# A change to a kernel

A Trainium2 kernel in Tile for eight cores. Each change is traced through the code before it is run; then its result is given, and at the end why.

## The inputs

From the reference program:

~~~python
D_MODEL = 1024
BATCH = 1
SEQ = 256
DEPTH = 2
ATTN_HEADS = 8
HEAD_DIM = 64
ATTN_WIDTH = ATTN_HEADS * HEAD_DIM
CONV_GROUPS = 8
CONV_WIDTH = D_MODEL - ATTN_WIDTH
CONV_KERNEL = 31
MIX_IN = 3 * ATTN_WIDTH + 2 * CONV_WIDTH
ROPE_THETA = 10000.0
MOBA_BLOCK = 256
MOBA_TOPK = 3
MOBA_Q_CHUNK = 32
PEER_HEADS = 8
PEER_NKEYS = 128
PEER_EXPERTS = PEER_NKEYS * PEER_NKEYS
PEER_QDIM = 256
PEER_HALF = PEER_QDIM // 2
PEER_TOPK = 16
PEER_TOK_CHUNK = 128
DEEPNORM_ALPHA = (2 * DEPTH) ** 0.25
DEEPNORM_BETA = (8 * DEPTH) ** -0.25
LN_EPS = 1e-5
kernel_name = "hymba_moba_conformer_peer_deepnorm"
_drawn_inputs = setup_float32
def setup_float32(seed: int = 0) -> dict:
    key = jax.random.key(0)
    ks = jax.random.split(key, 16)
    f32 = jnp.float32
    x = jax.random.normal(ks[0], (BATCH, SEQ, D_MODEL), f32)
    col_scale = jnp.concatenate([
        jnp.ones((2 * ATTN_WIDTH,), f32),
        jnp.full((ATTN_WIDTH,), DEEPNORM_BETA, f32),
        jnp.ones((2 * CONV_WIDTH,), f32)])
    w_in = jax.random.normal(ks[1], (DEPTH, D_MODEL, MIX_IN), f32) * D_MODEL ** -0.5 * col_scale
    conv_w = jax.random.normal(ks[2], (DEPTH, CONV_KERNEL, CONV_WIDTH), f32) * CONV_KERNEL ** -0.5
    conv_b = 0.01 * jax.random.normal(ks[3], (DEPTH, CONV_WIDTH), f32)
    conv_ln_g = 1.0 + 0.01 * jax.random.normal(ks[4], (DEPTH, CONV_WIDTH), f32)
    conv_ln_b = 0.01 * jax.random.normal(ks[5], (DEPTH, CONV_WIDTH), f32)
    w_out = jax.random.normal(ks[6], (DEPTH, D_MODEL, D_MODEL), f32) * D_MODEL ** -0.5 * DEEPNORM_BETA
    ln1_g = 1.0 + 0.01 * jax.random.normal(ks[7], (DEPTH, D_MODEL), f32)
    ln1_b = 0.01 * jax.random.normal(ks[8], (DEPTH, D_MODEL), f32)
    peer_wq = jax.random.normal(ks[9], (DEPTH, D_MODEL, PEER_HEADS * PEER_QDIM), f32) * D_MODEL ** -0.5
    peer_keys = jax.random.normal(ks[10], (DEPTH, PEER_HEADS, 2, PEER_NKEYS, PEER_HALF), f32) * PEER_HALF ** -0.5
    peer_u = jax.random.normal(ks[11], (DEPTH, PEER_EXPERTS, D_MODEL), f32) * D_MODEL ** -0.5
    peer_v = jax.random.normal(ks[12], (DEPTH, PEER_EXPERTS, D_MODEL), f32) * DEEPNORM_BETA
    ln2_g = 1.0 + 0.01 * jax.random.normal(ks[13], (DEPTH, D_MODEL), f32)
    ln2_b = 0.01 * jax.random.normal(ks[14], (DEPTH, D_MODEL), f32)
    return {"x": x, "w_in": w_in, "conv_w": conv_w, "conv_b": conv_b,
            "conv_ln_g": conv_ln_g, "conv_ln_b": conv_ln_b, "w_out": w_out,
            "ln1_g": ln1_g, "ln1_b": ln1_b, "peer_wq": peer_wq, "peer_keys": peer_keys,
            "peer_u": peer_u, "peer_v": peer_v, "ln2_g": ln2_g, "ln2_b": ln2_b}
def setup_float32(seed=0):
    import zlib
    import numpy as np
    out = dict(_drawn_inputs(seed))
    spreads = {}
    factors = {'conv_b': 2.841, 'conv_ln_g': 3.419, 'conv_ln_b': 3.476}
    for name, (base, spread) in spreads.items():
        noise = np.random.default_rng([zlib.crc32(name.encode()), seed]).standard_normal(out[name].shape)
        drawn = base * np.exp(spread * noise) if base else spread * noise
        out[name] = __import__('jax').numpy.asarray(drawn.astype(out[name].dtype))
    for name, factor in factors.items():
        out[name] = (out[name] * factor).astype(out[name].dtype)
    return out
def setup_inputs():
    return {k: jnp.asarray(v).astype(jnp.bfloat16) for k, v in setup_float32(0).items()}
~~~

## The kernel

This version passes the check below. Parts that the changes do not touch are left out, as marked.

~~~python
import contextlib
import numpy as np
import concourse.bass as bass
from concourse import mybir
from concourse.masks import make_causal_mask, make_identity
F32 = mybir.dt.float32
BF16 = mybir.dt.bfloat16
F16 = mybir.dt.float16
I32 = mybir.dt.int32
ALU = mybir.AluOpType
ACTF = mybir.ActivationFunctionType
AX = mybir.AxisListType
P = 128
NC = 8
T = 256
TL = 32
KD = 8
# ... lines 18 to 30 left out
def _rope_tables():
# ... lines 32 to 37 left out
    tab = np.zeros((P, 2, T), np.float32)
# ... lines 39 to 41 left out
def kernel(tc, ins, outs):
    nc = tc.nc
    V, S, G, PE, SP = nc.vector, nc.scalar, nc.gpsimd, nc.tensor, nc.sync
    out = outs[0]
    x_in = ins["x"]
    w_in, w_out = ins["w_in"], ins["w_out"]
    SYNC = mybir.DependencyInfo(mybir.DependencyClass.Sync, mybir.DependencyReason.DATA)
    es = contextlib.ExitStack()
    with es:
        pool = lambda name, bufs: es.enter_context(tc.sbuf_pool(name=name, bufs=bufs))
        cst = pool("cst", 1)
        xch = pool("xch", 1)
        wk = pool("wk", 1)
        wk2 = pool("wk2", 2)
# ... lines 56 to 78 stand in the diff
        vpid = V.partition_id()
        def load_win(l):
            w = wk.tile([P, KD, 576], BF16, name="w_in_t")
            src = w_in[l].rearrange("(k p) c -> p k c", p=P)
            def one(j, c0):
                return lambda: SP.dma_start(out=w[:, :, c0:c0 + 64], in_=src[:, :, bass.ds(pid * 64 + 512 * j, 64)])
            return w, [one(j, c0) for j, c0 in ((4, 384), (3, 256), (0, 0), (1, 64), (2, 512))]
        def prep_win(w, part):
            if part == 0:
                V.tensor_copy(out=w[:, :, 448:512], in_=w[:, :, 384:448])
                V.tensor_copy(out=w[:, :, 320:384], in_=w[:, :, 256:320])
                return
            src = w[:, :, 0:128].rearrange("p k (g h d) -> p k g h d", g=2, h=2)
            dst = w[:, :, 128:256].rearrange("p k (g h d) -> p k g h d", g=2, h=2)
            for h in range(2):
                for g in range(2):
                    V.tensor_copy(out=dst[:, :, g, h, :], in_=src[:, :, g, 1 - h, :])
# ... lines 96 to 106 stand in the diff
        S.preload_act_table_set("natural_log_exp_and_others")
        LQ = []
        def fill(n, inst=None):
            for i in range(n):
                if not LQ:
                    return
                d = LQ.pop(0)()
                if i == 0 and inst is not None:
# ... lines 115 to 124 stand in the diff
            ky_t[l] = ky = wk.tile([P, 2, P], BF16, name="ky")
            src = ins["peer_wq"][l].rearrange("(k p) c -> p k c", p=P)
            LQ.append(lambda: SP.dma_start(out=ky[:], in_=ins["peer_keys"][l, 0].rearrange("c k d -> k c d")))
            LQ.append(lambda: SP.dma_start(out=t[:, 0:4], in_=src[:, 0:4]))
            LQ.append(lambda: SP.dma_start(out=t[:, 4:8], in_=src[:, 4:8]))
        def q_u(l, a, b):
            def one(e):
                def f():
                    t = p_unat.tile([P, 1024], BF16, name="un")
                    us[l].append(t)
                    return SP.dma_start(out=t[:], in_=ins["peer_u"][l, e * P:(e + 1) * P, :])
                return f
            LQ.extend(one(e) for e in range(a, b))
        def q_v(l):
            def one(e):
                def f():
                    t = p_v.tile([P, 1024], BF16, name="vt")
                    vs[l].append(t)
                    return SP.dma_start(out=t[:], in_=ins["peer_v"][l, e * P:(e + 1) * P, :])
                return f
            LQ.extend(one(e) for e in range(16))
        ident = cst.tile([P, P], BF16, name="ident")
# ... lines 147 to 172 stand in the diff
                k = 2 * k2 + kk
                for a in range(2):
                    PE.transpose(tp[:, kk, a * P:(a + 1) * P], x_sb[:, a, k * P:(k + 1) * P], ident[:])
# ... lines 176 to 192 stand in the diff
        G.iota(iota_2[:], pattern=[[1, P], [0, 2]], base=0, channel_multiplier=0,
               allow_small_or_imprecise_dtypes=True)
        iota_i = cst.tile([P, 16, 16], BF16, name="iota_i")
        G.iota(iota_i[:], pattern=[[1, 16], [0, 16]], base=0, channel_multiplier=0,
               allow_small_or_imprecise_dtypes=True)
        blocks = ((0, 1, 0, 16, 0), (1, 16, 0, 1, 16), (1, 4, 1, 8, 31), (4, 8, 1, 3, 52))
        io = cst.tile([P, 60], I32, name="io")
        for a0, a1, b0, b1, o in blocks:
# ... lines 201 to 212 stand in the diff
        def bc_t(ap, n):
# ... lines 214 to 230 stand in the diff
            V.tensor_copy(out=hb[:], in_=h[:])
            st = ps.tile([P, 2, TL], F32, name="st", tag="ps")
            for k in range(KD):
# ... lines 234 to 253 stand in the diff
            sem_i[0] += 1
            inc = cc.remote_dma_broadcast_einops(dst, src, remote_sem=sem, **kw)
# ... lines 256 to 307 stand in the diff
                V.tensor_copy(out=xk[:, k:k + 4, :].rearrange("p k (r t) -> p k r t", r=NC),
                              in_=src[:, :, k:k + 4, :].rearrange("p r k t -> p k r t"))
            return xk
# ... lines 311 to 317 stand in the diff
            def proj(c0, n=P):
                t = ps.tile([P, T], F32, name="pj", tag="ps")
                for k in range(KD):
                    m = PE.matmul(t[:], lhsT=w[:, k, c0:c0 + n], rhs=xT[:, :, k, :], start=k == 0, stop=k == KD - 1)
                return t, m
            g_ps, m_g = proj(384)
            eg = wk.tile([P, T], F32, name="eg")
            S.activation(out=eg[:], in_=g_ps[:], func=ACTF.Exp, scale=-1.0)
# ... lines 326 to 332 stand in the diff
            qk_ps, _ = proj(0)
            r1 = wk.tile([P, T], F32, name="r1")
            V.tensor_tensor(out=r1[:], in0=qk_ps[:], in1=rope[:, 0, :], op=ALU.mult)
            sw_ps, _ = proj(128)
            cv = ps.tile([P, T], F32, name="cv", tag="ps")
            for j in range(16):
                m_cv = PE.matmul(cv[:], lhsT=D[:, j, :], rhs=U[:, 2 * j:2 * j + T], start=j == 0, stop=j == 15)
            if l == 1:
                fill(6, m_g)
            r2 = wk.tile([P, T], F32, name="r2")
            V.tensor_tensor(out=r2[:], in0=sw_ps[:], in1=rope[:, 1, :], op=ALU.mult)
            qk = wk.tile([P, T], BF16, name="qk")
            V.tensor_tensor(out=qk[:], in0=r1[:], in1=r2[:], op=ALU.add)
            kk_ = wk.tile([64, T], BF16, name="kk_")
            V.tensor_copy(out=kk_[:], in_=qk[64:128, :])
# ... lines 348 to 355 stand in the diff
                PE.matmul(s_ps[:, 0:n], lhsT=qk[0:64, a * P:(a + 1) * P], rhs=kk_[:, 0:n], start=True, stop=False)
                PE.matmul(s_ps[:, n - P:n], lhsT=ident[:], rhs=cmask[:], start=False, stop=True)
                nmx = wk2.tile([P, 1], F32, name="nmx")
                V.tensor_reduce(out=nmx[:], in_=s_ps[:, 0:n], axis=AX.X, op=ALU.max, negate=True)
                pe_ = wk2.tile([P, T], BF16, name="pe_")
                ssum = wk2.tile([P, 1], F32, name="ssum")
# ... lines 362 to 433 stand in the diff
                q_wq(1)
# ... lines 435 to 523 stand in the diff
                qT = wk2.tile([P, 3, 16], BF16, name="qT")
                V.tensor_copy(out=qT[:], in_=tq[:])
                qvs.append(qT[:].rearrange("p q (b t) -> p q b t", t=2))
                gsl.append(wk.tile([P, NC, 16, 16], BF16, name="gs", tag=f"gs{j}"))
            def onehots(j, c):
                shp = [P, 4, P, 2]
                io2 = iota_2[:].unsqueeze(1).to_broadcast(shp)
# ... lines 531 to 538 stand in the diff
                    for t in range(4):
                        b, u = 2 * hf + t // 2, t % 2
                        PE.matmul(gp[:, t, :], lhsT=ohb[:, b, :, u], rhs=oha[:, b, :, u], start=True, stop=True)
                    t0 = 8 * c + 4 * hf
# ... lines 543 to 590 stand in the diff
                    m = PE.matmul(yr[:, k, 16 * j:16 * j + 16], lhsT=yd[j][:, k * P:(k + 1) * P], rhs=selM[:],
                                  start=True, stop=True)
                    if k == 0:
# ... lines 594 to 615 stand in the diff
                    ot = ps.tile([TL, 4, P], BF16, name="ot", tag="ps")
# ... lines 617 to 621 stand in the diff
~~~

## The check

Each version is built for the chip and then run in the instruction-level simulator with its race detector on. The run must end, and the outputs must be finite and agree with the reference within bounds. A version can fail by a data race, a semaphore race, a deadlock, NaN or inf, wrong values, a read of memory that it has not written, or a refusal by the build. The simulator fills memory that was never written with NaN and refuses most reads of bytes that still belong to an earlier tile. Tile gives a tile its slot at its first write; tiles of one tag take their slots in the order in which the code first writes them, while other ready work may be reordered; a deadlock over slots is found when the kernel is built.

## Change 1, to the kernel above

~~~diff
--- before.py
+++ after.py
@@ -56,23 +56,21 @@
         p_unat = pool("unat", 4)
         p_uT = pool("uT", 16)
         p_v = pool("v", 16)
-        ps = es.enter_context(tc.psum_pool(name="ps", bufs=4))
-        psy = es.enter_context(tc.psum_pool(name="psy", bufs=4))
+        ps = es.enter_context(tc.psum_pool(name="ps", bufs=8))
         es.enter_context(tc.manual_schedule())
-        cvd = xch.tile([64, NC, TL], F16, name="cvd")
-        mx = xch.tile([P, NC, TL], F16, name="mx")
+        cvd = xch.tile([P, 4, TL], F16, name="cvd")
+        mxa = xch.tile([P, 4, TL], F16, name="mxa")
         x1d = xch.tile([P, NC, KD, TL], F16, name="x1d")
         tkd = [xch.tile([16, NC, 3, 16], BF16, name=f"tkd{j}") for j in range(2)]
         gd = [xch.tile([P, NC, 16, 16], BF16, name=f"gd{j}") for j in range(2)]
         yd = [xch.tile([P, 1024], BF16, name=f"yd{j}") for j in range(2)]
         x2d = xch.tile([P, NC, KD, TL], F16, name="x2d")
-        wo = xch.tile([P, NC, 1024], BF16, name="wo")
-        fin = wo[0:TL]
+        fin = xch.tile([P, NC, 256], BF16, name="fin")
+        wo = wk.tile([P, NC, 1024], BF16, name="wo")
         x_sb = wk.tile([P, 2, 1024], BF16, name="x_sb", tag="gs0")
         SP.dma_start(out=x_sb[:, 0, :], in_=x_in[0, 0:P, :])
         S.dma_start(out=x_sb[:, 1, :], in_=x_in[0, P:2 * P, :])
-        cprm = cst.tile([P, 2, 64], BF16, name="cprm")
-        V.memset(cprm[:], 0.0)
+        cprm = cst.tile([64, 2, 64], BF16, name="cprm")
         S.dma_start(out=cprm[0:62, 0, :], in_=ins["conv_w"].rearrange("l t c -> (l t) c"))
         S.dma_start(out=cprm[62:64, 0, :], in_=ins["conv_b"][:, :])
         pid = SP.partition_id()
@@ -96,11 +94,13 @@
         w0, wl = load_win(0)
         for f in wl:
             f()
-        prm = cst.tile([64, P], BF16, name="prm")
+        prm = cst.tile([80, P], BF16, name="prm")
         for i, n in enumerate(("ln1_g", "ln1_b", "ln2_g", "ln2_b")):
             S.dma_start(out=prm[16 * i:16 * i + 16, :], in_=ins[n].rearrange("l (k c) -> (l k) c", c=P))
-        S.dma_start(out=cprm[64:80, 0, :], in_=ins["conv_ln_g"].rearrange("l (r c) -> (l r) c", c=64))
-        S.dma_start(out=cprm[80:96, 0, :], in_=ins["conv_ln_b"].rearrange("l (r c) -> (l r) c", c=64))
+        for i, n in enumerate(("conv_ln_g", "conv_ln_b")):
+            for l in range(2):
+                S.dma_start(out=prm[64 + 8 * i + 4 * l:68 + 8 * i + 4 * l, :].rearrange("q (r p) -> q r p", p=16),
+                            in_=ins[n][l].rearrange("(r q p) -> q r p", r=NC, q=4))
         rope_d = nc.inline_tensor(_rope_tables(), name="rope_tab")
         rope = cst.tile([P, 2, T], F32, name="rope")
         S.dma_start(out=rope[:], in_=rope_d[:])
@@ -115,10 +115,11 @@
                     tc.add_manual_dep(d.ins, inst.ins.name, SYNC, reason="pace the prefetch")
         def q_wo(l):
             t = wo
-            def one(p0, c0, r):
+            def one(h, q):
                 return lambda: SP.dma_start(
-                    out=t[p0:p0 + 64, r:r + 2], in_=w_out[l, c0 + 64 * r:c0 + 64 * r + 128, :].rearrange("(r c) d -> c r d", c=64))
-            LQ.extend(one(p0, c0, r) for r in range(0, NC, 2) for p0, c0 in ((0, 512), (64, 0)))
+                    out=t[:, 4 * (1 - h) + q, :],
+                    in_=w_out[l, 512 * h:512 * h + 512, :].rearrange("(r q p) d -> q r p d", r=NC, q=4)[q])
+            LQ.extend(one(h, q) for h in (1, 0) for q in range(4))
         wq_t, ky_t, us, vs = {}, {}, {0: [], 1: []}, {0: [], 1: []}
         def q_wq(l):
             wq_t[l] = t = wk.tile([P, KD, T], BF16, name="wq")
@@ -147,26 +148,29 @@
         make_identity(nc, ident[:])
         cmask = cst.tile([P, P], BF16, name="cmask")
         make_causal_mask(nc, cmask[:], mask_val=-1e30)
-        V.tensor_copy(out=cprm[:, 1, :], in_=cprm[:, 0, :])
         i2 = cst.tile([P, P], BF16, name="i2")
-        V.tensor_copy(out=i2[:], in_=ident[:])
-        V.tensor_copy(out=i2[0:64, 64:128], in_=ident[0:64, 0:64])
-        V.tensor_copy(out=i2[64:128, 0:64], in_=ident[64:128, 64:128])
-        pt2 = ps.tile([P, 512], BF16, name="pt2", tag="ps")
-        PE.transpose(pt2[:, 0:P], cprm[:].rearrange("p d c -> p (d c)"), ident[:])
-        cpt = cst.tile([P, P], F32, name="cpt")
-        V.tensor_copy(out=cpt[:, 0:64], in_=pt2[:, 0:64])
+        G.tensor_copy(out=i2[:], in_=ident[:])
+        G.tensor_copy(out=i2[0:64, 64:128], in_=ident[0:64, 0:64])
+        G.tensor_copy(out=i2[64:128, 0:64], in_=ident[64:128, 64:128])
+        U = wk.tile([P, 30 + T], F16, name="U")
+        G.memset(U[:], 0.0)
+        cc = es.enter_context(tc.collective(
+            replica_groups=[list(range(8))],
+            shared_outs=[cvd[:], mxa[:], x1d[:], tkd[0][:], tkd[1][:], gd[0][:], gd[1][:],
+                         yd[0][:], yd[1][:], x2d[:], fin[:]], sems=20))
+        cpt = cst.tile([P, 64], F32, name="cpt")
         def build_D(l):
             w2 = cst.tile([P, 16], BF16, name=f"w2_{l}")
             V.memset(w2[:], 0.0)
             V.tensor_copy(out=w2[0:64, 0:16], in_=cpt[0:64, 31 * l:31 * l + 31:2])
             V.tensor_copy(out=w2[64:128, 0:15], in_=cpt[64:128, 31 * l + 1:31 * l + 31:2])
             D = cst.tile([P, 16, P], BF16, name="convD")
-            G.tensor_tensor(out=D[:], in0=i2[:].unsqueeze(1).to_broadcast([P, 16, P]),
-                            in1=w2[:].unsqueeze(2).to_broadcast([P, 16, P]), op=ALU.mult)
+            for eng, a, b in ((G, 0, 10), (V, 10, 16)) if l == 0 else ((G, 0, 16),):
+                eng.tensor_tensor(out=D[:, a:b], in0=i2[:].unsqueeze(1).to_broadcast([P, b - a, P]),
+                                  in1=w2[:, a:b].unsqueeze(2).to_broadcast([P, b - a, P]), op=ALU.mult)
             return D
-        D0 = build_D(0)
         xT0 = wk.tile([P, NC, KD, TL], BF16, name="xT0", tag="gs1")
+        V.tensor_copy(out=cprm[:, 1, :], in_=cprm[:, 0, :])
         for k2 in range(4):
             tp = ps.tile([P, 2, T], BF16, name="tpx", tag="ps")
             for kk in range(2):
@@ -176,17 +180,20 @@
             f = S.copy if k2 % 2 else V.tensor_copy
             f(out=xT0[:, :, 2 * k2:2 * k2 + 2, :].rearrange("p r k t -> p k r t"),
               in_=tp[:].rearrange("p k (r t) -> p k r t", r=NC))
+            if k2 == 0:
+                pt2 = ps.tile([P, 512], BF16, name="pt2", tag="ps")
+                PE.transpose(pt2[:, 0:64], cprm[:].rearrange("p d c -> p (d c)"), ident[0:64, 0:64])
+                V.tensor_copy(out=cpt[:], in_=pt2[:, 0:64])
+                D0 = build_D(0)
         prep_win(w0, 0)
         ones_d = cst.tile([P, P], BF16, name="ones_d")
         G.memset(ones_d[:], 1.0 / 1024.0)
-        ones_c = cst.tile([64, 64], BF16, name="ones_c")
+        ones_c = cst.tile([P, P], BF16, name="ones_c")
         G.memset(ones_c[:], 1.0 / 512.0)
         epst = cst.tile([P, 1], F32, name="epst")
         G.memset(epst[:], EPS)
         onet = cst.tile([P, 1], F32, name="onet")
         G.memset(onet[:], 1.0)
-        U = wk.tile([P, 30 + T], F16, name="U")
-        G.memset(U[:], 0.0)
         iota_k = cst.tile([P, P], I32, name="iota_k")
         G.iota(iota_k[:], pattern=[[1, P]], base=0, channel_multiplier=0)
         iota_2 = cst.tile([P, P, 2], BF16, name="iota_2")
@@ -201,12 +208,12 @@
             na, nb = a1 - a0, b1 - b0
             G.iota(io[:, o:o + na * nb], pattern=[[16, na], [1, nb]], base=16 * a0 + b0, channel_multiplier=0)
         selM = cst.tile([P, 16], BF16, name="selM")
-        lnp = cst.tile([P, 4, 2, KD], F32, name="lnp")
+        prt = cst.tile([P, 80], F32, name="prt")
+        lnp = prt[:, 0:64].rearrange("p (a l k) -> p a l k", a=4, l=2)
         def late_params():
             pt = ps.tile([P, 512], BF16, name="pt", tag="ps")
-            PE.transpose(pt[:, 0:64], prm[:], ident[0:64, 0:64])
-            V.tensor_copy(out=lnp[:].rearrange("p a l k -> p (a l k)"), in_=pt[:, 0:64])
-            V.tensor_copy(out=cpt[:, 64:128], in_=pt2[:, 64:128])
+            PE.transpose(pt[:, 0:80], prm[:], ident[0:80, 0:80])
+            V.tensor_copy(out=prt[:], in_=pt[:, 0:80])
             with nc.allow_low_precision("sums of one nonzero term"):
                 V.tensor_reduce(out=selM[:], in_=ident[:].rearrange("p (r t) -> p t r", r=NC), axis=AX.X, op=ALU.add)
         res = wk2.tile([P, KD, TL], F32, name="rn")
@@ -214,17 +221,23 @@
             return ap.unsqueeze(1).to_broadcast([ap.shape[0], n, TL])
         def bc_k(ap, n):
             return ap.unsqueeze(2).to_broadcast([ap.shape[0], n, TL])
-        def rstd(st, n, nm):
-            msq = wk.tile([n, TL], F32, name="msq" + nm)
-            S.activation(out=msq[:], in_=st[0:n, 0, :], func=ACTF.Square)
-            var = wk.tile([n, TL], F32, name="var" + nm)
-            V.tensor_tensor(out=var[:], in0=st[0:n, 1, :], in1=msq[:], op=ALU.subtract)
-            lv = wk.tile([n, TL], F32, name="lv" + nm)
-            S.activation(out=lv[:], in_=var[:], func=ACTF.Ln, bias=epst[0:n, 0:1])
-            rs = wk.tile([n, TL], F32, name="rs" + nm)
+        def norm(x, st, g, b, out_t, n, nm, mid=None, last=None):
+            xc = x[1]
+            msq = wk.tile([P, TL], F32, name="msq" + nm)
+            S.activation(out=msq[:], in_=st[:, 0, :], func=ACTF.Square)
+            V.tensor_tensor(out=xc[:], in0=x[0][:], in1=bc_t(st[:, 0, :], n), op=ALU.subtract)
+            var = wk.tile([P, TL], F32, name="var" + nm)
+            V.tensor_tensor(out=var[:], in0=st[:, 1, :], in1=msq[:], op=ALU.subtract)
+            V.tensor_tensor(out=xc[:], in0=xc[:], in1=bc_k(g, n), op=ALU.mult)
+            lv = wk.tile([P, TL], F32, name="lv" + nm)
+            S.activation(out=lv[:], in_=var[:], func=ACTF.Ln, bias=epst[:, 0:1])
+            rs = wk.tile([P, TL], F32, name="rs" + nm)
             S.activation(out=rs[:], in_=lv[:], func=ACTF.Exp, scale=-0.5)
-            return rs
-        def layernorm(h, l, which, dt):
+            if mid:
+                mid()
+            V.tensor_tensor(out=xc[:], in0=xc[:], in1=bc_t(rs[:], n), op=ALU.mult)
+            V.tensor_tensor(out=out_t[:], in0=xc[:], in1=bc_k(b, n), op=ALU.add)
+        def layernorm(h, l, which, dt, after_stats=None):
             sq = wk.tile([P, KD, TL], BF16, name="sq")
             S.activation(out=sq[:], in_=h[:], func=ACTF.Square)
             hb = wk.tile([P, KD, TL], BF16, name="hb")
@@ -234,20 +247,12 @@
                 PE.matmul(st[:, 0, :], lhsT=ones_d[:], rhs=hb[:, k, :], start=k == 0, stop=k == KD - 1)
             for k in range(KD):
                 PE.matmul(st[:, 1, :], lhsT=ones_d[:], rhs=sq[:, k, :], start=k == 0, stop=k == KD - 1)
-            rs = rstd(st, P, "d")
-            V.tensor_tensor(out=h[:], in0=h[:], in1=bc_t(st[:, 0, :], KD), op=ALU.subtract)
-            V.tensor_tensor(out=h[:], in0=h[:], in1=bc_k(lnp[:, 2 * which, l, :], KD), op=ALU.mult)
-            V.tensor_tensor(out=h[:], in0=h[:], in1=bc_t(rs[:], KD), op=ALU.mult)
             xb = wk.tile([P, KD, TL], dt, name="xb")
-            V.tensor_tensor(out=xb[:], in0=h[:], in1=bc_k(lnp[:, 2 * which + 1, l, :], KD), op=ALU.add)
+            norm((h, h), st, lnp[:, 2 * which, l, :], lnp[:, 2 * which + 1, l, :], xb, KD, "d")
             rn = wk2.tile([P, KD, TL], F32, name="rn")
             if not (l and which):
                 G.tensor_tensor(out=rn[:], in0=h[:], in1=bc_k(lnp[:, 2 * which + 1, l, :], KD), op=ALU.add)
             return xb, rn
-        cc = es.enter_context(tc.collective(
-            replica_groups=[list(range(8))],
-            shared_outs=[cvd[:], mx[:], x1d[:], tkd[0][:], tkd[1][:], gd[0][:], gd[1][:],
-                         yd[0][:], yd[1][:], x2d[:], wo[:]], sems=20))
         sem_i = [0]
         def exchange(dst, src, **kw):
             sem = cc.sems[sem_i[0]]
@@ -256,52 +261,63 @@
             cc.wait_inc(sem, inc, acquire=[dst])
         uTs = {0: [], 1: []}
         pend = []
-        def bg_evac():
-            for l, tp in pend:
+        def bgE(n=99):
+            while pend and n > 0:
+                l, tp = pend.pop(0)
+                n -= 1
                 uT = p_uT.tile([P, KD, P], BF16, name="uT")
                 S.copy(out=uT[:, 0:4, :], in_=tp[:, 0:4, :])
                 V.tensor_copy(out=uT[:, 4:8, :], in_=tp[:, 4:8, :])
                 uTs[l].append(uT)
-            pend.clear()
         done_u = {0: 0, 1: 0}
-        def bg(l, n):
-            bg_evac()
+        def bgT(l, n):
             for _ in range(n):
-                e = done_u[l]
-                if e >= 16 or l > 1:
+                e = done_u.get(l, 16)
+                if e >= 16:
                     return
                 done_u[l] += 1
                 while len(us[l]) <= e:
                     fill(1)
-                tp = psy.tile([P, KD, P], BF16, name="tpu", tag="yt")
+                tp = ps.tile([P, KD, P], BF16, name="tpu", tag="ps")
                 for k in range(KD):
                     PE.transpose(tp[:, k, :], us[l][e][:, k * P:(k + 1) * P], ident[:])
                 pend.append((l, tp))
         wfs = {}
-        def fold_a(l):
+        def fold_t(l):
             wq, ky = wq_t[l], ky_t[l]
-            kyT = wk.tile([P, 2, P], BF16, name="kyT")
-            tp = ps.tile([P, 2, P], BF16, name="tpk", tag="ps")
+            tpk = ps.tile([P, 2, P], BF16, name="tpk", tag="ps")
             for hf in range(2):
-                PE.transpose(tp[:, hf, :], ky[:, hf, :], ident[:])
-            V.tensor_copy(out=kyT[:], in_=tp[:])
-            wqT = wk.tile([P, 2, 1024], BF16, name="wqT")
+                PE.transpose(tpk[:, hf, :], ky[:, hf, :], ident[:])
+            tpq = []
             for hf in range(2):
                 tp = ps.tile([P, 1024], BF16, name="tpq", tag="ps")
                 for k in range(KD):
                     PE.transpose(tp[:, k * P:(k + 1) * P], wq[:, k, hf * P:(hf + 1) * P], ident[:])
-                S.copy(out=wqT[:, hf, 0:512], in_=tp[:, 0:512])
-                V.tensor_copy(out=wqT[:, hf, 512:1024], in_=tp[:, 512:1024])
+                tpq.append(tp)
+            return tpk, tpq
+        def fold_e(tpk, tpq):
+            kyT = wk.tile([P, 2, P], BF16, name="kyT")
+            wqT = wk.tile([P, 2, 1024], BF16, name="wqT")
+            for hf in range(2):
+                S.copy(out=wqT[:, hf, 0:512], in_=tpq[hf][:, 0:512])
+                V.tensor_copy(out=wqT[:, hf, 512:1024], in_=tpq[hf][:, 512:1024])
+                if hf == 0:
+                    V.tensor_copy(out=kyT[:], in_=tpk[:])
             return wqT, kyT
-        def fold_b(l, wqT, kyT):
-            wfs[l] = wf = wk.tile([P, KD, T], F16, name="wf")
+        def fold_m(wqT, kyT):
+            fps = []
             for k in range(0, KD, 2):
                 fp = ps.tile([P, 2, T], F32, name="fp", tag="ps")
                 for kk in range(2):
                     for hf in range(2):
                         PE.matmul(fp[:, kk, hf * P:(hf + 1) * P], lhsT=wqT[:, hf, (k + kk) * P:(k + kk + 1) * P],
                                   rhs=kyT[:, hf, :], start=True, stop=True)
-                (V.tensor_copy if k % 4 else S.copy)(out=wf[:, k:k + 2, :], in_=fp[:])
+                fps.append(fp)
+            return fps
+        def fold_w(l, fps):
+            wfs[l] = wf = wk.tile([P, KD, T], F16, name="wf")
+            for i, fp in enumerate(fps):
+                (V.tensor_copy if i % 2 else S.copy)(out=wf[:, 2 * i:2 * i + 2, :], in_=fp[:])
         def relay(src, dt):
             xk = wk.tile([P, KD, T], dt, name="xk")
             for k in range(0, KD, 4):
@@ -311,7 +327,7 @@
         w, D, xT = w0, D0, xT0
         q_wq(0)
         q_wo(0)
-        fill(5)
+        fill(7)
         q_u(0, 0, 16)
         for l in range(2):
             nl = l + 1
@@ -326,7 +342,8 @@
             S.activation(out=eg[:], in_=eg[:], func=ACTF.Ln, bias=onet[:, 0:1])
             S.activation(out=eg[:], in_=eg[:], func=ACTF.Exp, scale=-1.0)
             a_ps, _ = proj(256)
-            prep_win(w, 1)
+            if l == 0:
+                prep_win(w, 1)
             xk = relay(xT, BF16 if l == 0 else F16)
             V.tensor_tensor(out=U[0:64, 30:30 + T], in0=a_ps[0:64, :], in1=eg[0:64, :], op=ALU.mult)
             V.tensor_tensor(out=U[64:128, 29:29 + T], in0=a_ps[64:128, :], in1=eg[64:128, :], op=ALU.mult)
@@ -348,8 +365,8 @@
             mixc = wk.tile([64, NC, TL], F16, name="mixc")
             S.activation(out=mixc[:].rearrange("p s t -> p (s t)"), in_=cv[0:64, :], func=ACTF.Identity,
                          bias=cpt[0:64, 62 + l:63 + l])
-            exchange(cvd[:], mixc[:], rearrange="R p S c -> S p R c")
-            s_t, pe_t, ss_t, nm_t = [], [], [], []
+            exchange(cvd[:], mixc[:], rearrange="R (q p) S c -> S (R p) q c", sizes=dict(q=4, p=16))
+            pe_t, ss_t = [], []
             for a in range(2):
                 n = P * (a + 1)
                 s_ps = ps.tile([P, T], F32, name="s_ps", tag="ps")
@@ -362,72 +379,80 @@
                 S.activation(out=pe_[:, 0:n], in_=s_ps[:, 0:n], func=ACTF.Exp, bias=nmx[:, 0:1], accum_out=ssum[:, 0:1])
                 pe_t.append(pe_)
                 ss_t.append(ssum)
-            v_sb = wk.tile([P, 2, 2, 64], BF16, name="v_sb")
+            v_sb = wk.tile([P, 2, 64], BF16, name="v_sb")
             vp = ps.tile([P, 2, 64], F32, name="vps", tag="ps")
             for a in range(2):
                 for k in range(KD):
                     PE.matmul(vp[:, a, :], lhsT=xk[:, k, a * P:(a + 1) * P], rhs=w[:, k, 512:576],
                               start=k == 0, stop=k == KD - 1)
+            if l == 0:
+                late_params()
             ptps = ps.tile([P, 2, T], BF16, name="ptps", tag="ps")
             for a in range(2):
                 n = P * (a + 1)
                 rin = wk2.tile([P, 1], F32, name="rin")
                 V.reciprocal(out=rin[:], in_=ss_t[a][:])
                 V.tensor_scalar(out=pe_t[a][:, 0:n], in0=pe_t[a][:, 0:n], scalar1=rin[:, 0:1], scalar2=None, op0=ALU.mult)
+                if a == 0:
+                    V.tensor_copy(out=v_sb[:], in_=vp[:])
                 for b in range(a + 1):
                     PE.transpose(ptps[:, b, a * P:(a + 1) * P], pe_t[a][:, b * P:(b + 1) * P], ident[:])
-            V.tensor_copy(out=v_sb[:], in_=vp[:].unsqueeze(2).to_broadcast([P, 2, 2, 64]))
-            csq = wk.tile([64, NC, TL], BF16, name="csq")
+            csq = wk.tile([P, 4, TL], BF16, name="csq")
             S.activation(out=csq[:], in_=cvd[:], func=ACTF.Square)
             st = ps.tile([P, 2, TL], F32, name="stc", tag="ps")
-            for r in range(NC):
-                m_c = PE.matmul(st[0:64, 0, :], lhsT=ones_c[:], rhs=cvd[:, r, :], start=r == 0, stop=r == NC - 1)
-            fill(2 if l else 6, m_c)
-            for r in range(NC):
-                PE.matmul(st[0:64, 1, :], lhsT=ones_c[:], rhs=csq[:, r, :], start=r == 0, stop=r == NC - 1)
+            for r in range(4):
+                m_c = PE.matmul(st[:, 0, :], lhsT=ones_c[:], rhs=cvd[:, r, :], start=r == 0, stop=r == 3)
+                if r == 0:
+                    fill(2 if l else 6, m_c)
+            for r in range(4):
+                PE.matmul(st[:, 1, :], lhsT=ones_c[:], rhs=csq[:, r, :], start=r == 0, stop=r == 3)
             pT = wk.tile([P, 2, T], BF16, name="pT")
             V.tensor_copy(out=pT[:, 0, :], in_=ptps[:, 0, :])
             V.tensor_copy(out=pT[:, 1, P:T], in_=ptps[:, 1, P:T])
-            o_ps = ps.tile([P, T], F32, name="o_ps", tag="ps")
-            PE.matmul(o_ps[:, 0:T], lhsT=v_sb[:, 0].rearrange("p a c -> p (a c)"), rhs=pT[:, 0, :], start=True, stop=False)
-            PE.matmul(o_ps[:, P:T], lhsT=v_sb[:, 1].rearrange("p a c -> p (a c)"), rhs=pT[:, 1, P:T], start=False, stop=True)
-            if l == 0:
-                late_params()
-            cn = wk.tile([64, NC, TL], F32, name="cn", tag="r1")
-            rs = rstd(st, 64, "c")
-            V.tensor_tensor(out=cn[:], in0=cvd[:], in1=bc_t(st[0:64, 0, :], NC), op=ALU.subtract)
-            mixa = wk.tile([P, NC, TL], F16, name="mixa")
-            V.tensor_copy(out=mixa[64:128].rearrange("p s t -> p (s t)"), in_=o_ps[64:128, :])
-            exchange(mx[64:128], mixa[64:128], rearrange="R p S c -> S p R c")
-            if l == 0:
-                fold = fold_a(l)
-            V.tensor_tensor(out=cn[:], in0=cn[:], in1=bc_k(cpt[0:64, 64 + 8 * l:72 + 8 * l], NC), op=ALU.mult)
-            V.tensor_tensor(out=cn[:], in0=cn[:], in1=bc_t(rs[:], NC), op=ALU.mult)
-            V.tensor_tensor(out=cn[:], in0=cn[:], in1=bc_k(cpt[0:64, 80 + 8 * l:88 + 8 * l], NC), op=ALU.add)
-            ce = wk.tile([64, NC, TL], F32, name="ce", tag="r2")
+            o_ps = ps.tile([64, T], F32, name="o_ps", tag="ps")
+            PE.matmul(o_ps[:, 0:T], lhsT=v_sb[:, 0], rhs=pT[:, 0, :], start=True, stop=False)
+            PE.matmul(o_ps[:, P:T], lhsT=v_sb[:, 1], rhs=pT[:, 1, P:T], start=False, stop=True)
+            def send_attn():
+                mixa = wk.tile([64, NC, TL], F16, name="mixa")
+                V.tensor_copy(out=mixa[:].rearrange("p s t -> p (s t)"), in_=o_ps[:])
+                exchange(mxa[:], mixa[:], rearrange="R (q p) S c -> S (R p) q c", sizes=dict(q=4, p=16))
+            if l == 0:
+                fold = fold_t(0)
+            else:
+                bgT(1, 4)
+            cn = wk.tile([P, 4, TL], F32, name="cn")
+            mxc = wk.tile([P, 4, TL], F16, name="mxc")
+            norm((cvd, cn), st, prt[:, 64 + 4 * l:68 + 4 * l], prt[:, 72 + 4 * l:76 + 4 * l], cn, 4, "c", mid=send_attn)
+            ce = wk.tile([P, 4, TL], F32, name="ce")
             S.activation(out=ce[:], in_=cn[:], func=ACTF.Exp, scale=-1.0)
-            S.activation(out=ce[:], in_=ce[:], func=ACTF.Ln, bias=onet[0:64, 0:1])
+            S.activation(out=ce[:], in_=ce[:], func=ACTF.Ln, bias=onet[:, 0:1])
             S.activation(out=ce[:], in_=ce[:], func=ACTF.Exp, scale=-1.0)
-            if l == 0:
-                fold_b(l, *fold)
+            V.tensor_tensor(out=mxc[:], in0=cn[:], in1=ce[:], op=ALU.mult)
+            if l == 0:
                 V.tensor_copy(out=res[:], in_=xT0[:, bass.ds(vpid, 1), :, :].rearrange("p o k t -> p (o k) t"))
-            V.tensor_tensor(out=mx[0:64], in0=cn[:], in1=ce[:], op=ALU.mult)
-            bg(l, 2)
+                fold = fold_e(*fold)
+            else:
+                bgE(4)
             op = ps.tile([P, KD, TL], F32, name="op", tag="ps")
             for d in range(KD):
-                for r in range(NC):
-                    m_o = PE.matmul(op[:, d, :], lhsT=wo[:, r, d * P:(d + 1) * P], rhs=mx[:, r, :],
-                                    start=r == 0, stop=r == NC - 1)
-                    if d == 0 and r == 0:
+                for r in range(8):
+                    m_o = PE.matmul(op[:, d, :], lhsT=wo[:, r, d * P:(d + 1) * P],
+                                    rhs=mxc[:, r, :] if r < 4 else mxa[:, r - 4, :], start=r == 0, stop=r == 7)
+                    if d == 0 and r == 4:
                         fill(6, m_o)
-            bg(l, 0)
+            if l == 0:
+                fold = fold_m(*fold)
+            else:
+                bgT(1, 3)
             h = wk.tile([P, KD, TL], F32, name="h")
             V.scalar_tensor_tensor(out=h[:], in0=res[:], scalar=ALPHA, in1=op[:], op0=ALU.mult, op1=ALU.add)
             xb, res = layernorm(h, l, 0, F16)
             exchange(x1d[:], xb[:], repeat="R p k t -> S p R k t")
-            bg(l, 4)
-            if l == 0:
+            if l == 0:
+                fold_w(0, fold)
                 D = build_D(1)
+                bgT(0, 2)
+                bgE()
                 q_v(0)
                 w_n, wl = load_win(1)
                 LQ.extend(wl)
@@ -435,89 +460,114 @@
                 q_wo(1)
                 q_u(1, 0, 16)
                 q_v(1)
+            else:
+                bgE()
+                bgT(1, 16)
+                bgE()
             x1k = wk.tile([P, 2, KD, NC, 16], F16, name="x1k", tag="xk")
             sps = []
             for j in range(2):
-                r = V.tensor_copy(out=x1k[:, j].rearrange("p k r t -> p k r t"),
-                              in_=x1d[:].rearrange("p r k (j t) -> p j k r t", j=2)[:, j])
+                r = V.tensor_copy(out=x1k[:, j], in_=x1d[:].rearrange("p r k (j t) -> p j k r t", j=2)[:, j])
                 if j == 0:
-                    fill(9, r)
+                    fill(10, r)
                 sp = ps.tile([P, 2, P], F32, name="sp", tag="ps")
                 for k in range(KD):
                     PE.matmul(sp[:].rearrange("p h k -> p (h k)"), lhsT=x1k[:, j, k].rearrange("p r t -> p (r t)"),
                               rhs=wfs[l][:, k, :], start=k == 0, stop=k == KD - 1)
                 sps.append(sp)
-            bg(l, 4)
             H = wk.tile([P, 16, T], BF16, name="H")
-            def hpair(p):
-                while done_u[l] < 2 * p + 2 and done_u[l] < 16:
-                    bg(l, 2)
-                if len(uTs[l]) < 2 * p + 2:
-                    bg(l, 2)
-                hp = ps.tile([P, 2, T], F32, name="hp", tag="ps")
-                for ee in range(2):
-                    for k in range(KD):
-                        PE.matmul(hp[:, ee, :], lhsT=uTs[l][2 * p + ee][:, k, :], rhs=x1d[:, :, k, :],
-                                  start=k == 0, stop=k == KD - 1)
-                return lambda: S.activation(out=H[:, 2 * p:2 * p + 2, :], in_=hp[:], func=ACTF.Gelu)
+            hps = []
+            gelu_q = []
+            hold_gelu = [True]
+            def he(e):
+                if len(uTs[l]) <= e:
+                    bgT(l, 2 if done_u[l] <= e else 0)
+                    bgE()
+                if e % 2 == 0:
+                    hps.append(ps.tile([P, 2, T], F32, name="hp", tag="ps"))
+                hp = hps[-1]
+                for k in range(KD):
+                    PE.matmul(hp[:, e % 2, :], lhsT=uTs[l][e][:, k, :], rhs=x1d[:, :, k, :],
+                              start=k == 0, stop=k == KD - 1)
+                if e % 2:
+                    gelu_q.append((hp, e - 1))
+                if not hold_gelu[0]:
+                    flush_gelu()
+            def flush_gelu():
+                while gelu_q:
+                    hp, e = gelu_q.pop(0)
+                    S.activation(out=H[:, e:e + 2, :], in_=hp[:], func=ACTF.Gelu)
             def topk(j):
                 sk = wk2.tile([P, 2, P], F32, name="sk")
                 V.scalar_tensor_tensor(out=sk[:].bitcast(I32), in0=sps[j][:].bitcast(I32),
                                        scalar=-128, in1=iota_k[:].unsqueeze(1).to_broadcast([P, 2, P]),
                                        op0=ALU.bitwise_and, op1=ALU.bitwise_or)
+                yield
                 M = wk2.tile([P, 2, 16], F32, name="M")
                 sk2 = wk2.tile([P, 2, P], F32, name="sk2")
                 for c in range(2):
                     V.max(out=M[:, c, 0:8], in_=sk[:, c, :])
+                    yield
                 for c in range(2):
                     V.match_replace(out=sk2[:, c, :], in_to_replace=M[:, c, 0:8], in_values=sk[:, c, :], imm_value=NEG)
+                    yield
                 for c in range(2):
                     V.max(out=M[:, c, 8:16], in_=sk2[:, c, :])
+                    yield
+                cb = wk2.tile([P, 60], F32, name="cb")
+                for i, (a0, a1, b0, b1, o) in enumerate(blocks):
+                    na, nb = a1 - a0, b1 - b0
+                    V.tensor_tensor(out=cb[:, o:o + na * nb].rearrange("p (a b) -> p a b", a=na),
+                                    in0=M[:, 0, a0:a1].unsqueeze(2).to_broadcast([P, na, nb]),
+                                    in1=M[:, 1, b0:b1].unsqueeze(1).to_broadcast([P, na, nb]), op=ALU.add)
+                    yield
+                V.scalar_tensor_tensor(out=cb[:].bitcast(I32), in0=cb[:].bitcast(I32), scalar=-256,
+                                       in1=io[:], op0=ALU.bitwise_and, op1=ALU.bitwise_or)
+                yield
                 ti = wk2.tile([P, 2, 16], I32, name="ti")
                 V.tensor_scalar(out=ti[:], in0=M[:].bitcast(I32), scalar1=127, scalar2=None, op0=ALU.bitwise_and)
                 tibx = wk2.tile([P, 2, 16, 16], BF16, name="tibx")
                 G.tensor_copy(out=tibx[:], in_=ti[:].unsqueeze(3).to_broadcast([P, 2, 16, 16]))
-                cb = wk2.tile([P, 60], F32, name="cb")
-                for a0, a1, b0, b1, o in blocks:
-                    na, nb = a1 - a0, b1 - b0
-                    V.tensor_tensor(out=cb[:, o:o + na * nb].rearrange("p (a b) -> p a b", a=na),
-                                    in0=M[:, 0, a0:a1].unsqueeze(2).to_broadcast([P, na, nb]),
-                                    in1=M[:, 1, b0:b1].unsqueeze(1).to_broadcast([P, na, nb]), op=ALU.add)
-                V.scalar_tensor_tensor(out=cb[:].bitcast(I32), in0=cb[:].bitcast(I32), scalar=-256,
-                                       in1=io[:], op0=ALU.bitwise_and, op1=ALU.bitwise_or)
+                yield
                 B = wk2.tile([P, 16], F32, name="B")
                 cb2 = wk2.tile([P, 60], F32, name="cb2")
                 V.max(out=B[:, 0:8], in_=cb[:])
+                yield
                 V.match_replace(out=cb2[:], in_to_replace=B[:, 0:8], in_values=cb[:], imm_value=NEG)
-                V.max(out=B[:, 8:16], in_=cb2[:])
                 nb0 = wk2.tile([P, 1], F32, name="nb0")
                 V.tensor_scalar(out=nb0[:], in0=B[:, 0:1], scalar1=-1.0, scalar2=None, op0=ALU.mult)
+                yield
+                V.max(out=B[:, 8:16], in_=cb2[:])
+                yield
                 ge = wk2.tile([P, 16], F32, name="ge")
                 zs = wk2.tile([P, 1], F32, name="zs")
-                S.preload_act_table_set("natural_log_exp_and_others")
                 S.activation(out=ge[:], in_=B[:], func=ACTF.Exp, bias=nb0[:, 0:1], accum_out=zs[:, 0:1])
                 ab = wk2.tile([P, 2, 16], I32, name="ab")
                 V.tensor_scalar(out=ab[:, 0, :], in0=B[:].bitcast(I32), scalar1=4, scalar2=15,
                                 op0=ALU.logical_shift_right, op1=ALU.bitwise_and)
                 V.tensor_scalar(out=ab[:, 1, :], in0=B[:].bitcast(I32), scalar1=15, scalar2=None, op0=ALU.bitwise_and)
+                yield
                 abb = wk2.tile([P, 2, 16], BF16, name="abb")
                 V.tensor_copy(out=abb[:], in_=ab[:])
+                yield
                 eq = wk2.tile([P, 2, 16, 16], BF16, name="eq")
                 V.tensor_tensor(out=eq[:], in0=abb[:].unsqueeze(2).to_broadcast([P, 2, 16, 16]),
                                 in1=iota_i[:].unsqueeze(1).to_broadcast([P, 2, 16, 16]), op=ALU.is_equal)
+                yield
                 V.tensor_tensor(out=eq[:], in0=eq[:], in1=tibx[:], op=ALU.mult)
+                rz = wk2.tile([P, 1], F32, name="rz")
+                V.reciprocal(out=rz[:], in_=zs[:])
+                yield
                 tk = wk2.tile([P, 3, 16], BF16, name="tk")
+                V.tensor_scalar(out=tk[:, 2, :], in0=ge[:], scalar1=rz[:, 0:1], scalar2=None, op0=ALU.mult)
                 with nc.allow_low_precision("sums of one nonzero integer below 128"):
                     V.tensor_reduce(out=tk[:, 0:2, :], in_=eq[:].rearrange("p h i k -> p h k i"), axis=AX.X, op=ALU.add)
-                rz = wk2.tile([P, 1], F32, name="rz")
-                V.reciprocal(out=rz[:], in_=zs[:])
-                V.tensor_scalar(out=tk[:, 2, :], in0=ge[:], scalar1=rz[:, 0:1], scalar2=None, op0=ALU.mult)
                 exchange(tkd[j][:], tk[:], rearrange="R (S p) q k -> S p R q k")
             gsl, qvs = [], []
             def gather_tk(j):
                 tsrc = wk2.tile([16, 3, NC, 16], BF16, name="tsrc")
                 r = V.tensor_copy(out=tsrc[:], in_=tkd[j][:].rearrange("p r q k -> p q r k"))
-                fill(3, r)
+                fill((2, 4)[j], r)
                 tq = ps.tile([P, 3, 16], BF16, name="tq", tag="ps")
                 for q in range(3):
                     PE.transpose(tq[:, q, :], tsrc[:, q].rearrange("p r k -> p (r k)"), ident[0:16, 0:16])
@@ -531,8 +581,8 @@
                 bq = lambda q: qvs[j][:, q, 4 * c:4 * c + 4, :].unsqueeze(2).to_broadcast(shp)
                 ohb = wk2.tile([P, 4, P, 2], BF16, name="ohb")
                 oha = wk2.tile([P, 4, P, 2], BF16, name="oha")
+                V.tensor_tensor(out=oha[:], in0=io2, in1=bq(0), op=ALU.is_equal)
                 V.tensor_tensor(out=ohb[:], in0=io2, in1=bq(1), op=ALU.is_equal)
-                V.tensor_tensor(out=oha[:], in0=io2, in1=bq(0), op=ALU.is_equal)
                 V.tensor_tensor(out=oha[:], in0=oha[:], in1=bq(2), op=ALU.mult)
                 for hf in range(2):
                     gp = ps.tile([P, 4, P], F32, name="gp", tag="ps")
@@ -543,48 +593,59 @@
                     S.copy(out=gsl[j][:, :, :, t0:t0 + 4].rearrange("p s i t -> p t (s i)"), in_=gp[:])
             def send_g(j):
                 exchange(gd[j][:], gsl[j][:], rearrange="R p S i t -> S p R i t")
-            ge0 = hpair(0)
-            ge0()
-            ge1 = hpair(1)
-            ge1()
-            g2 = hpair(2)
-            topk(0)
-            g2()
-            hpair(3)()
-            g4 = hpair(4)
-            topk(1)
-            g4()
+            t0, t1 = topk(0), topk(1)
+            for _ in range(7):
+                next(t0)
+            for _ in t0:
+                next(t1)
+            for _ in t1:
+                pass
+            for e in range(7):
+                he(e)
+            hold_gelu[0] = False
             gather_tk(0)
+            flush_gelu()
+            he(7)
+            he(8)
             onehots(0, 0)
-            hpair(5)()
+            he(9)
             onehots(0, 1)
             send_g(0)
-            hpair(6)()
+            he(10)
+            he(11)
             gather_tk(1)
+            he(12)
             onehots(1, 0)
-            hpair(7)()
+            he(13)
             onehots(1, 1)
             send_g(1)
-            yr = ps.tile([P, KD, TL], F32, name="yr", tag="ps")
-            def ymm(j):
+            he(14)
+            he(15)
+            ghs = []
+            for j in range(2):
                 gh = wk.tile([P, 16, P], BF16, name="gh", tag=("wqT", "xk")[j])
-                yp = [psy.tile([P, 512], F32, name="yp", tag="yt") for _ in range(2)]
                 for q in range(4):
                     v = V.tensor_tensor(
                         out=gh[:, 4 * q:4 * q + 4, :].rearrange("p i (r t) -> p i r t", r=NC),
                         in0=H[:, 4 * q:4 * q + 4, :].rearrange("p i (r j t) -> p i r j t", r=NC, j=2)[:, :, :, j],
                         in1=gd[j][:, :, 4 * q:4 * q + 4, :].rearrange("p r i t -> p i r t"), op=ALU.mult)
-                    if q == 0:
-                        fill((2, 8)[j], v)
-                    for e in range(4 * q, 4 * q + 4):
-                        while len(vs[l]) <= e:
-                            fill(1)
-                        for hf in range(2):
-                            PE.matmul(yp[hf][:], lhsT=gh[:, e, :], rhs=vs[l][e][:, 512 * hf:512 * hf + 512],
-                                      start=e == 0, stop=e == 15)
+                    if q == 0 and j == 1:
+                        fill(8, v)
+                ghs.append(gh)
+            def ymm(j):
+                gh = ghs[j]
+                yp = [ps.tile([P, 512], F32, name="yp", tag="ps") for _ in range(2)]
+                order = [(e, hf) for e in range(16) for hf in range(2)] if j == 0 else [(e, hf) for hf in range(2) for e in range(16)]
                 ys = wk2.tile([P, 1024], BF16, name="ys")
-                S.copy(out=ys[:, 0:512], in_=yp[0][:])
-                V.tensor_copy(out=ys[:, 512:1024], in_=yp[1][:])
+                for e, hf in order:
+                    while len(vs[l]) <= e:
+                        fill(1)
+                    PE.matmul(yp[hf][:], lhsT=gh[:, e, :], rhs=vs[l][e][:, 512 * hf:512 * hf + 512],
+                              start=e == 0, stop=e == 15)
+                    if e == 15:
+                        o = 512 * hf
+                        S.copy(out=ys[:, o:o + 256], in_=yp[hf][:, 0:256])
+                        V.tensor_copy(out=ys[:, o + 256:o + 512], in_=yp[hf][:, 256:512])
                 exchange(yd[j][:], ys[:], rearrange="R (S p) c -> S (R p) c")
             def ysum(j, n):
                 for k in range(KD):
@@ -594,22 +655,26 @@
                         fill(n, m)
             ymm(0)
             S.preload_act_table_set("natural_log_exp_and_others")
+            if l == 0:
+                prep_win(w_n, 0)
+                prep_win(w_n, 1)
             ymm(1)
-            ysum(0, 6)
-            if l == 0:
-                fold = fold_a(1)
-                bg(nl, 1)
+            yr = ps.tile([P, KD, TL], F32, name="yr", tag="ps")
+            ysum(0, 8)
+            if l == 0:
+                fold = fold_t(1)
+                fold = fold_e(*fold)
+                fold = fold_m(*fold)
             ysum(1, 4)
             h = wk.tile([P, KD, TL], F32, name="h")
             V.scalar_tensor_tensor(out=h[:], in0=res[:], scalar=ALPHA, in1=yr[:], op0=ALU.mult, op1=ALU.add)
             xb, res = layernorm(h, l, 1, BF16 if l else F16)
             if l == 0:
                 exchange(x2d[:], xb[:], repeat="R p k t -> S p R k t")
-                fold_b(1, *fold)
-                bg(nl, 3)
+                bgT(1, 4)
+                fold_w(1, fold)
                 xT, w = x2d, w_n
-                prep_win(w, 0)
-                bg(nl, 2)
+                bgE()
             else:
                 of = wk.tile([TL, 1024], BF16, name="of")
                 for i in range(2):
@@ -617,5 +682,7 @@
                     for k in range(4):
                         PE.transpose(ot[:, k, :], xb[:, 4 * i + k, :], ident[:])
                     (S.copy if i else V.tensor_copy)(out=of[:, 512 * i:512 * i + 512], in_=ot[:].rearrange("p k c -> p (k c)"))
-                exchange(fin, of[:], repeat="R p c -> S p R c")
-                SP.dma_start(out=out[0].rearrange("(r t) d -> t r d", r=NC), in_=fin)
+                exchange(fin[:], of[:], repeat="R p (a c) -> S (a p) R c", sizes=dict(a=4))
+                ov = out[0].rearrange("(r t) (a c) -> a t r c", r=NC, a=4)
+                for a in range(4):
+                    (SP, S)[a % 2].dma_start(out=ov[a], in_=fin[TL * a:TL * a + TL])
~~~

### Trace

1. The hunks, in order.
 - Pools: `ps` goes from 4 to 8 buffers and `psy` goes. `cvd` becomes [P,4,TL], `mx` becomes `mxa`, `fin` gets its own tile, `wo` moves to `wk`, `cprm` has 64 rows.
 - `prm` grows to 80 rows. `q_wo` now queues 8 DMAs of another shape.
 - Setup: `i2` copies and `U` go to G, the collective opens earlier, `pt2` is read at once, `build_D` is split over G and V.
 - `prt` replaces `lnp`. `norm` is shared.
 - `bg` becomes `bgT`/`bgE` on tag `ps`; fold splits into `fold_t/e/m/w`.
 - Main loop: `fill(7)`, `prep_win(w, 1)` only for l == 0, exchanges with 16-partition blocks, `fill(10, r)`, `topk` as generators, held gelus, `fill((2, 4)[j], r)`.
 - Tail: both `gh` built first, `prep_win(w_n, ...)` between `ymm(0)` and `ymm(1)`, `ysum(0, 8)`, and the old `prep_win(w, 0)` removed. The output leaves in four DMAs.

2. Parameters. `cprm` rows 0-61 and 62-63 are written by DMA, and half 1 is copied by V before the transpose, so all 64×128 entries exist. The transpose gives [128,64], and `cpt` is [P,64]; its largest column is 62 + l = 63. In `prm`, rows 64 + 8i + 4l to 67 + 8i + 4l cover 64..79, each of 8×16 = 128 columns. `prt[:, 64+4l]` reads gammas and `prt[:, 72+4l]` betas. The layout (r p) on the partition axis matches `S (R p) q c`. This closes.

3. Do 8 slots of tag `ps` suffice for held tiles? While gelus are held, `he(0)`..`he(6)` open 4 `hp` tiles, plus 2 `tpu` at a time and then one `tq`: at most 7. Would strict rotation break this, since the ninth tile after the first `hp` arrives before `flush_gelu`? In the code before the change, `pt2` was held over four `tpx` tiles with 4 buffers until `late_params`; rotation would have stopped that. Slots therefore come from whatever is free. Layer 0 fold: `tpk`, two `tpq`, `stc`, `o_ps` make 5; later four `fp`, `op`, `st` make 6. Layer 0 end: four `fp` and four `tpu` make 8, after `yr` and `st` have been read by V work traced earlier. Layer 1: four `tpu` with `stc` and `o_ps` make 6, and `bgT(1, 16)` opens 16 - 4 - 4 - 3 = 5. No slot deadlock appears.

4. Can the `un` loads on SP block something? With 4 slots, un 6 waits for the transposes of un 2, which `he(2)` issues after x1d arrives. That hangs only if exchanges queue behind SP. Before the change, layer 1's `fill(6, m_g)` already issued un 10, which waits on un 6's transposes behind the `cvd` statistics; that passed, so exchanges are not held by that SP queue.

5. The load queue has to be counted, because `fill` pops one DMA per trip and nothing else issues these loads. Contents, in append order: `q_wq(0)` 3, `q_wo(0)` 8, `q_u(0)` 16, `q_v(0)` 16, `load_win(1)` 5, `q_wq(1)` 3, `q_wo(1)` 8, `q_u(1)` 16, `q_v(1)` 16. The window loads of layer 1 are therefore entries 44 to 48.

6. Pops in layer 0, as traced:
 - `fill(7)`: total 7 (ky, two wq, four wo).
 - `fill(2 if l else 6, m_c)`: total 13 (four wo, un 0-1).
 - `fill(6, m_o)`: total 19 (un 2-7).
 - `fill(10, r)`: total 29 (un 8-15, v 0-1).
 - `gather_tk(0)` with 2: total 31; `gather_tk(1)` with 4: total 35 (v to 7).
 - `fill(8, v)` at q == 0, j == 1: total 43 (v 8-15).
 `fill(6, m_g)` is under `if l == 1`, so it adds nothing. `while len(us[l]) <= e: fill(1)` in `bgT` never fires: `us[0]` has 8 tiles at the first call and 16 from `fill(10)`.

7. `ymm(0)` has `while len(vs[l]) <= e: fill(1)`; `vs[0]` already holds 16, so it pops nothing. The total stays 43 = 3 + 8 + 16 + 16, just short of the first `load_win(1)` entry.

8. Next comes `if l == 0: prep_win(w_n, 0); prep_win(w_n, 1)`. Its first line is `V.tensor_copy(out=w[:, :, 448:512], in_=w[:, :, 384:448])`. Who writes columns 384:448 of `w_n`? Only the lambda `one(4, 384)`, entry 44, and it has not been called. `ymm(1)` pops nothing either. The five loads come out in `ysum(0, 8)` (5 window loads and 3 for `wq`), after `prep_win`. Could a dependency turn this round? Tile by itself draws no dependency on a DMA that has not yet been emitted: the later DMA becomes a write after these reads, so it is ordered behind them.

9. Memory involved: `w_n` shares tag `w_in_t` in `wk` with one buffer, so its slot is layer 0's `w0`. `w_n` takes it at its first write, which is now this V copy. The source columns 384:448 then hold `w0`'s bytes, never written under `w_n`. The same holds for 256:320 and 0:128 in the later copies. The removed `prep_win(w, 0)` stood after `ysum` had issued the loads, and the removed unconditional `prep_win(w, 1)` ran in layer 1; neither remains to redo the work for layer 1.

10. Remaining places. `gh` for j = 0 and 1 use tags `wqT` and `xk`, whose layer 0 readers are done; `fold_e(1)` takes `wqT` after `ymm(0)` reads it. `fin` is written at partition a·32 + t, and the four output DMAs read 32 partitions each. G reads only SBUF in the added `i2` and `convD` work. The added buffers are a few KiB at most.

11. Weighing: slots, parameter layouts and exchanges close. The copy in `prep_win(w_n, 0)` is certain on every schedule, since program order alone puts the read ahead of the only writer. The simulator refuses most reads of bytes left by an earlier tile, so the forecast for this V copy is a failure there, before any wrong value could reach the output.

Verdict before the run: it reads memory that it has not written, or goes out of bounds (chance of passing: 4 in 100).

### Result

The version read memory that it had not written, or went out of bounds.

~~~text
concourse.bass_interp.WorkerFailure: Worker process crashed during simulation: 1 (exit code 1), 2 (exit code 1), 3 (exit code 1), 4 (exit code 1), 5 (exit code 1), 6 (exit code 1), 7 (exit code 1), 8 (exit code 1)
Worker 1 raised RuntimeError: Attempt to read data for sbuf tensor w_in_t_625 (id: 94) accessed memory that's potentially conflicting with
- w_in_t_142 (line 79, id: 20)
(The other workers' errors are in this exception's `raised`, and on stderr.)
~~~

## Trying a fix

Steps 7 to 9 found it: w_in_t_625 is `w_n`, and w_in_t_142 is layer 0's `w0`, whose bytes the first copy reads. With 43 pops, `prep_win(w_n, 0)` precedes loads 44 to 48. Five more pops before `ymm(0)` supply them and keep the early preparation.

~~~diff
--- before.py
+++ after.py
@@ -631,5 +631,5 @@
                         in1=gd[j][:, :, 4 * q:4 * q + 4, :].rearrange("p r i t -> p i r t"), op=ALU.mult)
                     if q == 0 and j == 1:
-                        fill(8, v)
+                        fill(13, v)
                 ghs.append(gh)
             def ymm(j):
~~~

In layer 0 the pops now reach 48 before `ymm(0)`, so all five window DMAs precede `prep_win` and its copies wait for them. `ysum(0, 8)` reaches 56, past the `wq` entries 49 to 51 that `fold_t(1)` needs; `ysum(1, 4)` reaches 60, and `bgT(1, 4)` reaches 63 as before. Layer 1 empties the queue earlier anyway. No tile is added. The risk left is a fault in PSUM slots, SBUF space or exchanges that this crash hid. Chance of passing: 78 in 100.

The patched version passed the check.

The pass confirms the count: with five more pops the window loads are issued before the copies, which then wait for them. It does not test the other placement, `prep_win` after `ysum(0, 8)`, and the version was not run on a chip. The patch cures the fault and keeps the early preparation. It gives up the later issue of those loads, which were paced by `ysum(0, 8)`, and it also moves the issue of entries 52 to 60 to an earlier place in the code. By the count, that other placement would also do.

## Why change 1 failed

Tile by itself orders a read behind a load only if the load is issued first in program order, and the checker refuses most reads of an earlier tile's bytes. Before the change, `ymm(0)` brought the pops from 34 to 43 and `fill(8)` in `ymm(1)` to 51, ahead of both `prep_win` calls. On a chip (not run), the duplicated and swapped columns would keep layer 0's weights, so layer 1 would be wrong.

The trace in hindsight. Steps 5 to 9 decided it. Two statements in the trace are false. Step 1 says that `U` goes to G, but `G.memset(U[:], 0.0)` was on G before and only moves earlier. Step 9 says the removed `prep_win(w, 0)` "stood after `ysum` had issued the loads". In the kernel before, `fill((2, 8)[j], v)` in `ymm(1)` had issued the window loads before `ysum(0, 6)`. Step 6's "never fires" holds only for the pops that it lists: at the end of layer 0 the same loop in `bgT(1, 4)` brings the pops from 55 to 63. The finding is untouched.

Step 4 infers how exchanges queue from an earlier pass: the code of the collective that `exchange` calls is not printed. The patched version keeps the `ps` pool, parameter layouts and exchanges of steps 2 to 4, which settles those doubts for the check.

To carry over. When a change moves a read of a tile whose loads sit in a hand-popped queue, count the pops issued before the new place against the position of those loads, since Tile by itself does not order a read behind a load not yet issued.
